# A change to a kernel

A Trainium2 kernel in Tile. Each change is traced through the code before it is run; then its result is given, and at the end why.

## The inputs

From the reference program:

~~~python
D_MODEL = 1024
BATCH = 1
SEQ = 512
DEPTH = 1
GRID_W = 64
CTX_LEN = 256
N_HEADS = 16
Q_RANK = 256
KV_RANK = 128
NOPE_DIM = 64
ROPE_DIM = 32
V_DIM = 64
ROPE_THETA = 10000.0
Q_BLOCK = 128
ATTN_SCALE = (NOPE_DIM + ROPE_DIM) ** -0.5
CONV_CH = D_MODEL
CONV_WIDTH = 31
CONV_HALF = CONV_WIDTH // 2
P_HEADS = 8
N_KEYS = 128
N_EXPERTS = N_KEYS * N_KEYS
P_DK = 256
P_TOPK = 16
P_CHUNK = 128
EPS = 1e-6
OFF_Q = 0
OFF_KV = Q_RANK
OFF_CONV = Q_RANK + KV_RANK + ROPE_DIM
OFF_GATE = OFF_CONV + 2 * CONV_CH
N_IN = OFF_GATE + 2 * D_MODEL
kernel_name = "hybrid_mla_conformer_peer_dit_layer"
_drawn_inputs = setup_inputs
def setup_inputs(seed: int = 0) -> dict:
    key = jax.random.key(seed)
    ks = jax.random.split(key, 30)
    nrm = lambda k, s, sc: jax.random.normal(k, s, jnp.float32) * sc
    D = D_MODEL
    return {
        "x": nrm(ks[0], (BATCH, SEQ, D), 1.0),
        "c": nrm(ks[1], (BATCH, D), 1.0),
        "ctx": nrm(ks[2], (BATCH, CTX_LEN, D), 1.0),
        "c_ctx": nrm(ks[3], (D,), 1.0),
        "w_mod": nrm(ks[4], (DEPTH, D, 6 * D), 0.5 * D ** -0.5),
        "b_mod": nrm(ks[5], (DEPTH, 6 * D), 0.01),
        "norm1_g": 1.0 + nrm(ks[6], (DEPTH, D), 0.02),
        "norm2_g": 1.0 + nrm(ks[7], (DEPTH, D), 0.02),
        "w_in": nrm(ks[8], (DEPTH, D, N_IN), D ** -0.5),
        "q_norm_g": 1.0 + nrm(ks[9], (DEPTH, Q_RANK), 0.02),
        "w_uq": nrm(ks[10], (DEPTH, Q_RANK, N_HEADS * (NOPE_DIM + ROPE_DIM)), Q_RANK ** -0.5),
        "kv_norm_g": 1.0 + nrm(ks[11], (DEPTH, KV_RANK), 0.02),
        "w_ukv": nrm(ks[12], (DEPTH, KV_RANK, N_HEADS * (NOPE_DIM + V_DIM)), KV_RANK ** -0.5),
        "w_o_mla": nrm(ks[13], (DEPTH, N_HEADS * V_DIM, D), (N_HEADS * V_DIM) ** -0.5),
        "conv_w": nrm(ks[14], (DEPTH, CONV_WIDTH, CONV_CH), CONV_WIDTH ** -0.5),
        "conv_b": nrm(ks[15], (DEPTH, CONV_CH), 0.01),
        "conv_ln_g": 1.0 + nrm(ks[16], (DEPTH, CONV_CH), 0.02),
        "conv_ln_b": nrm(ks[17], (DEPTH, CONV_CH), 0.01),
        "w_pw": nrm(ks[18], (DEPTH, CONV_CH, D), CONV_CH ** -0.5),
        "w_out": nrm(ks[19], (DEPTH, D, D), D ** -0.5),
        "w_pq": nrm(ks[20], (DEPTH, D, P_HEADS * P_DK), D ** -0.5),
        "sub_keys": nrm(ks[21], (DEPTH, P_HEADS, 2, N_KEYS, P_DK // 2), (P_DK // 2) ** -0.5),
        "u_experts": nrm(ks[22], (DEPTH, N_EXPERTS, D), D ** -0.5),
        "v_experts": nrm(ks[23], (DEPTH, N_EXPERTS, D), 1.0),
        "final_g": 1.0 + nrm(ks[24], (D,), 0.02),
    }
def setup_inputs(seed=0):
    import zlib
    import numpy as np
    out = dict(_drawn_inputs(seed))
    spreads = {}
    factors = {'ctx': 3.87,
     'norm1_g': 6.29,
     'q_norm_g': 8.0,
     'kv_norm_g': 8.0,
     'conv_b': 39.854,
     'conv_ln_g': 30.17,
     'conv_ln_b': 52.531,
     'final_g': 7.959,
     'norm2_g': 4.624}
    for name, (base, spread) in spreads.items():
        noise = np.random.default_rng([zlib.crc32(name.encode()), seed]).standard_normal(out[name].shape)
        drawn = base * np.exp(spread * noise) if base else spread * noise
        out[name] = __import__('jax').numpy.asarray(drawn.astype(out[name].dtype))
    for name, factor in factors.items():
        out[name] = (out[name] * factor).astype(out[name].dtype)
    return out
~~~

## The kernel

This version passes the check below.

~~~python
from contextlib import ExitStack
import numpy as np
import concourse.bass as bass
import concourse.tile as tile
from concourse import mybir
from concourse._compat import with_exitstack
F32 = mybir.dt.float32
BF16 = mybir.dt.bfloat16
F32R = mybir.dt.float32r
I32 = mybir.dt.int32
U32 = mybir.dt.uint32
AF = mybir.ActivationFunctionType
ALU = mybir.AluOpType
AX = mybir.AxisListType
PSUM = bass.MemoryType.PSUM
P = 128
D = 1024
KC = 8
SEQ = 512
CTX = 256
NKV = SEQ + CTX
NT = SEQ // P
NH = 16
NOPE = 64
ROPE = 32
HD = NOPE + ROPE
QR = 256
KVR = 128
W = 31
HALF = W // 2
PH = 8
TOPK = 16
NSLOT = PH * TOPK
EPS = 1e-6
SCALE = HD ** -0.5
NEG = -3.0e38
NCAND = 3 * TOPK + (TOPK - 3) * 4
RAW, PARTS, GPB, PTB, DPARTS = 3, 6, 6, 2, 4
RATE = dict(attn=3.5, first=0.01, merge=6, out=2, route=6, scatter=0.4, dense=4.1)
GP = 1
PSTEP, MODSTEP = 4, 2
PIECES, POFF = 1, 1
QPOS = (0, 0, 0)
GATES, GOFF, GSTEP = 4, 3, 6
LATE, N0, NU = 6, 0, 48
GROUPS = [[0, 1], [2, 3]]
GT = 2 * P
TB = 16
CB = 8
KEPT = (12,)
@with_exitstack
def tile_layer(ctx, tc, a, out):
    nc = tc.nc
    te, ve, se, ge, sy = nc.tensor, nc.vector, nc.scalar, nc.gpsimd, nc.sync
    consts = ctx.enter_context(tc.tile_pool(name="consts", bufs=1))
    dram = ctx.enter_context(tc.tile_pool(name="dram", bufs=1, space=bass.MemoryType.DRAM))
    wp = ctx.enter_context(tc.tile_pool(name="wp", bufs=1))
    k4 = ctx.enter_context(tc.tile_pool(name="k4", bufs=14))
    sp = ctx.enter_context(tc.tile_pool(name="sp", bufs=1))
    early = ctx.enter_context(ExitStack())
    ep = early.enter_context(tc.tile_pool(name="ep", bufs=1, side="right"))
    psA = ctx.enter_context(tc.tile_pool(name="psA", bufs=2, space=PSUM))
    psB = ctx.enter_context(tc.tile_pool(name="psB", bufs=2, space=PSUM))
    psV = ctx.enter_context(tc.tile_pool(name="psV", bufs=1, space=PSUM))
    def ps2():
        return psA.tile([P, 1024], F32, name="ps2")
    def ps1():
        return psB.tile([P, 512], F32, name="ps1")
    def big(name, dt=F32):
        return k4.tile([P, D], dt, name=name, tag="k4")
    turn = {"split": False, "w": -1}
    def wtile(name):
        turn["w"] = 0 if turn["split"] else (turn["w"] + 1) % (RAW + PARTS)
        if turn["w"] < RAW:
            return wp.tile([P, D], F32, name=name, tag="w", bufs=RAW)
        return wp.tile([P, D], F32, name=name, tag="wp", bufs=PARTS)
    def two(raw, alloc):
        h, l = alloc(), alloc()
        se.copy(h, raw)
        ve.tensor_sub(l, raw, h)
        return h, l
    def parts(raw):
        return two(raw, lambda: wp.tile([P, D], F32R, name="wp", tag="wp", bufs=PARTS))
    def wload(src, i, k=KC):
        raw = wtile("wt")
        sy.dma_start(raw, src[i])
        return tuple(t.rearrange("p (k c) -> p k c", k=k) for t in (parts(raw) if turn["split"] else (raw,)))
    def at(x, *i):
        return tuple(t[(slice(None),) + i] for t in x)
    def mm3(o, w, x, start, stop):
        if len(w) == 1:
            te.matmul(o, w[0], x[0], start=start, stop=stop)
            return
        te.matmul(o, w[0], x[0], start=start, stop=False)
        te.matmul(o, w[0], x[1], start=False, stop=False)
        te.matmul(o, w[1], x[0], start=False, stop=stop)
    ident = consts.tile([P, P], F32)
    sy.dma_start(ident, a["ident"])
    cols = consts.tile([P, 44], F32)
    sy.dma_start(cols, a["cols"])
    n1g, cvb, lng, lnb = (cols[:, 8 * i:8 * i + 8] for i in range(4))
    qng, kvg = cols[:, 32:34], cols[:, 34:35]
    ve.tensor_scalar(qng, qng, SCALE, None, op0=ALU.mult)
    eps_t = consts.tile([P, 1], F32)
    ve.memset(eps_t, EPS)
    ones = consts.tile([P, P], F32)
    ve.memset(ones, 1.0)
    hb = [ep.tile([P, KC, GT], F32, name=f"hb{i}") for i in range(2)]
    hh = tuple(t.bitcast(F32R) for t in hb)
    ckvT = ep.tile([P, NKV], F32)
    KT = [[ep.tile([P if j else HD, NKV], F32, name=f"KT{i}{j}") for j in range(2)] for i in range(2)]
    rows = dram.tile([4, D], F32, name="rows")
    x1d = dram.tile([NT, P, D], F32, name="x1d")
    hTd = dram.tile([P, KC, GT], F32, name="hTd")
    yd = dram.tile([P, KC, GT], F32, name="yd")
    G1R, B2R, A2R, G2R = range(4)
    A1 = consts.tile([P, 2, KC], F32)
    B1 = consts.tile([P, 2, KC], F32)
    A2 = consts.tile([P, KC], F32)
    B2 = consts.tile([P, KC], F32)
    rope = consts.tile([P, NT, 2, 4, 8], F32)
    ccz = consts.tile([P, KC, 32], F32)
    def rstd_of(ss, n, tag="rs"):
        r = sp.tile([P, ss.shape[1]], F32, name=tag, tag=tag, bufs=2)
        se.activation(r, ss, AF.Sqrt, bias=eps_t, scale=1.0 / n)
        ve.reciprocal(r, r)
        return r
    def squares(x, acc):
        scr = sp.tile([P, D], BF16, name="scr", tag="sgm", bufs=2)
        se.activation(scr[:, :x.shape[1]], x, AF.Square, accum_out=acc)
    def mod_part(r, k, ps):
        for hf in range(2):
            wt = wtile("wm")
            sy.dma_start(wt, a["wmod"][r, k, :, hf])
            for j in range(2):
                c = 2 * hf + j
                te.matmul(ps[32 * c:32 * c + 32], ccz[:, k], wt[:, 512 * j:512 * j + 512],
                          start=k == 0, stop=k == KC - 1, tile_position=(0, 32 * c))
    def mod_bias(r):
        modr = sp.tile([P, 512], F32, name="modr", tag="c2", bufs=2)
        sy.dma_start(modr, a["bm"][:, r])
        return modr
    def mod_end(r, ps, modr=None):
        modr = modr or mod_bias(r)
        ve.tensor_add(modr, ps, modr)
        if r == 2:
            ng = sp.tile([P, 512], F32, name="ng", tag="c2", bufs=2)
            sy.dma_start(ng, a["n2r"])
            ve.scalar_tensor_tensor(modr[0:64], modr[0:64], 1.0, ng[0:64], op0=ALU.add, op1=ALU.mult)
        if r:
            pT = ps1()
            for b in range(4):
                te.transpose(pT[:, b * P:(b + 1) * P], modr[:, b * P:(b + 1) * P], ident)
            for j in range(2):
                v = pT.rearrange("p (b q) -> p b q", b=4)[:, :, (64 if r == 1 else 0) + 32 * j]
                ve.tensor_copy((B2 if r == 1 else A2)[:, 4 * j:4 * j + 4], v)
            sy.dma_start(rows[2 * r - 2:2 * r].rearrange("v (j c) -> (v j) c", j=2), modr[0::32])
        return modr
    def row(q, t):
        sy.dma_start(t, (a["fg"] if q is None else rows[q]).partition_broadcast(P))
        return t
    def conv_in(y):
        def piece(m):
            glu = cvb_.tile([P, SEQ + 2 * HALF], F32, name="glu")
            ve.memset(glu[:, 0:HALF], 0.0)
            ve.memset(glu[:, SEQ + HALF:], 0.0)
            wg = wload(a["w_cg"], m)
            wa = wload(a["w_ca"], m)
            pg = ps1()
            pa = ps1()
            for o, w in ((pg, wg), (pa, wa)):
                for g, x in enumerate((hh, h2nd)):
                    for k in range(KC):
                        mm3(o[:, g * GT:(g + 1) * GT], at(w, k), at(x, k), k == 0, k == KC - 1)
            sg = sp.tile([P, SEQ], F32, name="sg", tag="c2", bufs=2)
            se.activation(sg, pg, AF.Sigmoid)
            ve.tensor_mul(glu[:, HALF:HALF + SEQ], pa, sg)
            yo = cvb_.tile([P, SEQ], F32, name="yo")
            se.activation(yo, glu[:, 0:SEQ], AF.Identity, bias=cvb[:, m:m + 1], scale=cvw[:, m, 0:1])
            for w in range(1, W - 1):
                ve.scalar_tensor_tensor(yo, glu[:, w:w + SEQ], cvw[:, m, w:w + 1], yo, op0=ALU.mult, op1=ALU.add)
            for o, c in ((y[:, m], slice(0, GT)), (yo[:, GT:], slice(GT, SEQ))):
                ve.scalar_tensor_tensor(o, glu[:, W - 1 + c.start:W - 1 + c.stop], cvw[:, m, W - 1:W], yo[:, c],
                                       op0=ALU.mult, op1=ALU.add)
            sy.dma_start(yd[:, m], yo[:, GT:])
        return [lambda m=m: piece(m) for m in range(KC)]
    def conv_norm(y):
        raw = [big("sT").rearrange("p (k t) -> p k t", k=4) for _ in range(2)]
        pm = ps2()
        for k in range(KC):
            te.matmul(pm[:, :GT], ones, y[:, k], start=k == 0, stop=k == KC - 1)
        mu = sp.tile([P, GT], F32, name="mu", tag="mu", bufs=2)
        se.mul(mu, pm[:, :GT], 1.0 / D)
        for q in range(2):
            yv = y[:, 4 * q:4 * q + 4]
            ve.tensor_sub(yv, yv, mu[:, None, :].to_broadcast([P, 4, GT]))
            se.activation(raw[q], yv, AF.Square)
        pv = ps2()
        for k in range(KC):
            te.matmul(pv[:, :GT], ones, raw[k // 4][:, k % 4], start=k == 0, stop=k == KC - 1)
        rd = sp.tile([P, GT], F32, name="rd", tag="mu", bufs=2)
        se.activation(rd, pv[:, :GT], AF.Sqrt, bias=eps_t, scale=1.0 / D)
        ve.reciprocal(rd, rd)
        hi, lo = [], []
        for q in range(2):
            yv = y[:, 4 * q:4 * q + 4]
            ve.tensor_mul(yv, yv, rd[:, None, :].to_broadcast([P, 4, GT]))
            for j in range(4):
                k = 4 * q + j
                se.activation(yv[:, j] if turn["split"] else raw[q][:, j], yv[:, j], AF.Silu, bias=lnb[:, k:k + 1], scale=lng[:, k:k + 1])
            if turn["split"]:
                h, l = two(yv, lambda: big("sp", F32R).rearrange("p (k t) -> p k t", k=4))
                hi.append(h)
                lo.append(l)
        return (hi, lo) if turn["split"] else (raw,)
    lc = ctx.enter_context(tc.tile_pool(name="lc", bufs=1))
    cvw = lc.tile([P, KC, W], F32)
    iota = lc.tile([P, P], F32)
    Wz = [lc.tile([P, 4, 63], F32, name=f"Wz{i}") for i in range(2)]
    for z in Wz:
        ge.memset(z, 0.0)
    conv = ctx.enter_context(ExitStack())
    cva = conv.enter_context(tc.tile_pool(name="cva", bufs=1))
    h2nd = tuple(cva.tile([P, KC, GT], F32R, name=f"h2nd{i}") for i in range(2))
    cvb_ = conv.enter_context(tc.tile_pool(name="cvb", bufs=2))
    y = ep.tile([P, KC, GT], F32, name="y", tag="y")
    pieces = conv_in(y)
    xs = []
    for i in range(6):
        t = big(f"x{i}")
        sy.dma_start(t, a["x"][i * P:(i + 1) * P] if i < NT else a["ctx"][(i - NT) * P:(i - NT + 1) * P])
        xs.append(t)
    with tc.tile_pool(name="tmp0", bufs=1) as t0:
        cc = t0.tile([P, KC, 2], F32)
        sy.dma_start(cc, a["cc"])
        ve.memset(ccz, 0.0)
        se.activation(ccz[:, :, 0:2], cc, AF.Silu)
        ss6 = t0.tile([P, 6], F32)
        for i in range(6):
            squares(xs[i], ss6[:, i:i + 1])
        rs6 = rstd_of(ss6, D)
        hT = [[big("hT").rearrange("p (k t) -> p k t", k=4) for _ in range(2)] for _ in range(2)]
        hcT = [big("hcT").rearrange("p (k t) -> p k t", k=4) for _ in range(2)]
        wkv = t0.tile([P, KC, KVR + ROPE], F32)
        kvn = t0.tile([P, 6, KVR + ROPE], F32)
        krp = t0.tile([P, 6, 3, ROPE], F32)
        sskv = t0.tile([P, 6], F32)
        ve.memset(krp, 0.0)
        ps = psV.tile([P, D], F32, name="acc")
        for k in range(KC):
            mod_part(0, k, ps[:, :512])
            if k == 4:
                modr = mod_bias(0)
        turn["split"] = True
        for i in range(6):
            ve.tensor_scalar(xs[i], xs[i], rs6[:, i:i + 1], None, op0=ALU.mult)
            pt = ps2()
            for k in range(KC):
                te.transpose(pt[:, k * P:(k + 1) * P], xs[i][:, k * P:(k + 1) * P], ident)
            o = [t[:, :, (i % 2) * P:(i % 2 + 1) * P] for t in (hT[i // 2] if i < NT else hcT)]
            ptv = pt.rearrange("p (k t) -> p k t", k=KC)
            ve.tensor_copy(o[0], ptv[:, :4])
            se.copy(o[1], ptv[:, 4:])
        sy.dma_start(cvw, a["cvw"])
        modr = mod_end(0, ps[:, :512], modr)
        pT = ps1()
        for b in range(4):
            te.transpose(pT[:, b * P:(b + 1) * P], modr[:, b * P:(b + 1) * P], ident)
        pTv = pT.rearrange("p (b q) -> p b q", b=4)
        for m in range(2):
            for j in range(2):
                ve.tensor_copy(B1[:, m, 4 * j:4 * j + 4], pTv[:, :, 32 * j + m])
                ve.scalar_tensor_tensor(A1[:, m, 4 * j:4 * j + 4], pTv[:, :, 64 + 32 * j + m], 1.0,
                                        n1g[:, 4 * j:4 * j + 4], op0=ALU.add, op1=ALU.mult)
        def modulate(m, t, k):
            if k % 2:
                se.activation(t, t, AF.Identity, bias=B1[:, m, k:k + 1], scale=A1[:, m, k:k + 1])
            else:
                ve.tensor_scalar(t, t, A1[:, m, k:k + 1], B1[:, m, k:k + 1], op0=ALU.mult, op1=ALU.add)
        for g, o in enumerate((hh, h2nd)):
            for q in range(2):
                ks = slice(4 * q, 4 * q + 4)
                v = hT[g][q]
                for k in range(4 * q, 4 * q + 4):
                    modulate(0, v[:, k % 4], k)
                se.copy(o[0][:, ks], v)
                ve.tensor_sub(o[1][:, ks], v, o[0][:, ks])
        for f in pieces[:1]:
            f()
        sy.dma_start(wkv, a["wkv"])
        sy.dma_start(rope, a["rope"])
        sy.dma_start(iota, a["iota"])
        for k in range(KC):
            modulate(1, hcT[k // 4][:, k % 4], k)
        for q in range(2):
            sy.dma_start(hTd[:, 4 * q:4 * q + 4], hT[1][q])
        for i in range(6):
            ps = ps1()
            for k in range(KC):
                l = (hT[i // 2] if i < NT else hcT)[k // 4][:, k % 4, (i % 2) * P:(i % 2 + 1) * P]
                te.matmul(ps[:, :KVR + ROPE], l, wkv[:, k], start=k == 0, stop=k == KC - 1)
            ve.tensor_copy(kvn[:, i], ps[:, :KVR + ROPE])
            squares(kvn[:, i, :KVR], sskv[:, i:i + 1])
        rskv = rstd_of(sskv, KVR)
        tmpr = t0.tile([P, NT, 4, 2, 8], F32)
        kr = kvn[:, 0:NT, KVR:].rearrange("p n (s h f) -> p n s h f", s=2, h=2)
        kro = krp[:, 0:NT, 1].rearrange("p n (s h f) -> p n s h f", s=2, h=2)
        cs, sn = rope[:, :, 0, 0:2], rope[:, :, 1, 0:2]
        ve.tensor_mul(tmpr[:, :, 0], kr[:, :, :, 0], cs)
        ve.tensor_mul(tmpr[:, :, 1], kr[:, :, :, 1], sn)
        ve.tensor_mul(tmpr[:, :, 2], kr[:, :, :, 1], cs)
        ve.tensor_mul(tmpr[:, :, 3], kr[:, :, :, 0], sn)
        ve.tensor_sub(kro[:, :, :, 0], tmpr[:, :, 0], tmpr[:, :, 1])
        ve.tensor_add(kro[:, :, :, 1], tmpr[:, :, 2], tmpr[:, :, 3])
        ve.tensor_copy(krp[:, NT:, 1], kvn[:, NT:, KVR:])
        ve.tensor_copy(krp[:, :, 2], krp[:, :, 1])
        for i in range(6):
            ve.tensor_scalar(kvn[:, i, :KVR], kvn[:, i, :KVR], rskv[:, i:i + 1], None, op0=ALU.mult)
        pk = ps2()
        for i in range(6):
            te.transpose(pk[:, i * P:(i + 1) * P], kvn[:, i, :KVR], ident)
        ve.tensor_scalar(ckvT, pk[:, :NKV], kvg, None, op0=ALU.mult)
        pk2 = ps2()
        for i in range(6):
            te.transpose(pk2[:3 * ROPE, i * P:(i + 1) * P], krp[:, i].rearrange("p a b -> p (a b)"), ident)
        for i in range(2):
            ve.tensor_copy(KT[i][1][:NOPE], pk2[:NOPE, :NKV])
            se.copy(KT[i][0][NOPE:HD], pk2[NOPE:HD, :NKV])
    ep2 = early.enter_context(tc.tile_pool(name="ep2", bufs=1, side="right"))
    def queries(tiles, hx):
        cqT = sp.tile([P, 2, GT], F32, name="cqT", tag="sgm", bufs=2)
        QT = [[None, None] for _ in tiles]
        return QT, [lambda: query_in(tiles, hx, cqT)] + [lambda hf=hf: query_half(tiles, cqT, QT, hf) for hf in range(2)]
    def query_in(tiles, hx, cqT):
        wq = [wload(a["w_q"], i, 4) for i in range(2)]
        cqn = sp.tile([P, 2, QR], F32, name="cqn", tag="c2", bufs=2)
        ssq = sp.tile([P, 2], F32, name="ssq", tag="ssq")
        for i, t in enumerate(tiles):
            ps = ps1()
            ts = slice(i * P, (i + 1) * P)
            for k in range(KC):
                w = wq[k // 4]
                mm3(ps[:, :QR], at(hx, k, ts), at(w, k % 4), k == 0, k == KC - 1)
            ve.tensor_copy(cqn[:, i], ps[:, :QR])
            squares(cqn[:, i], ssq[:, i:i + 1])
        rs = rstd_of(ssq, QR)
        for i, t in enumerate(tiles):
            ve.tensor_scalar(cqn[:, i], cqn[:, i], rs[:, i:i + 1], None, op0=ALU.mult)
            pt = ps1()
            for c in range(2):
                te.transpose(pt[:, c * P:(c + 1) * P], cqn[:, i, c * P:(c + 1) * P], ident)
            for c in range(2):
                ve.tensor_scalar(cqT[:, c, i * P:(i + 1) * P], pt[:, c * P:(c + 1) * P], qng[:, c:c + 1], None,
                                 op0=ALU.mult)
    def query_half(tiles, cqT, QT, hf):
        qn = [big("qn") for _ in tiles]
        for b in range(2):
            w = wtile("wuq")
            sy.dma_start(w[:, :2 * 384], a["wuq"][2 * hf + b])
            w = w[:, :2 * 384].rearrange("p (k c) -> p k c", k=2)
            for i in range(2):
                ps = ps1()
                for c in range(2):
                    te.matmul(ps[:, :384], cqT[:, c, i * P:(i + 1) * P], w[:, c], start=c == 0, stop=c == 1)
                se.copy(qn[i][:, 384 * b:384 * b + 384], ps[:, :384])
        for i, t in enumerate(tiles):
            q = qn[i][:, :8 * HD].rearrange("p (a c) -> p a c", a=4)[:, :, NOPE:NOPE + 2 * ROPE]
            q = q.rearrange("p a (s d f) -> p a s d f", s=4, d=2)
            q1, q2 = q[:, :, :, 0], q[:, :, :, 1]
            cb = rope[:, t, 0][:, None].to_broadcast([P, 4, 4, 8])
            sb = rope[:, t, 1][:, None].to_broadcast([P, 4, 4, 8])
            tm = sp.tile([P, 4, 4, 4, 8], F32, name="rt", tag="c2", bufs=2)
            ve.tensor_mul(tm[:, 0], q1, cb)
            ve.tensor_mul(tm[:, 1], q2, sb)
            ve.tensor_mul(tm[:, 2], q2, cb)
            ve.tensor_mul(tm[:, 3], q1, sb)
            ve.tensor_sub(q1, tm[:, 0], tm[:, 1])
            ve.tensor_add(q2, tm[:, 2], tm[:, 3])
            qt = big("QT")
            pt = ps2()
            for h in range(8):
                c0 = (h // 2) * 2 * HD + (h % 2) * NOPE
                n = P if h % 2 else HD
                te.transpose(pt[:n, h * P:(h + 1) * P], qn[i][:, c0:c0 + n], ident)
            pv = pt.rearrange("p (a b t) -> p a b t", b=2, t=P)
            qv = qt.rearrange("p (a b t) -> p a b t", b=2, t=P)
            ve.tensor_copy(qv[:HD, :, 0], pv[:HD, :, 0])
            se.copy(qv[:, :, 1], pv[:, :, 1])
            QT[i][hf] = qt
    def attention(tiles, QT, fillers, wide=False):
        split = turn["split"]
        wk, wv = ((big if split else wtile)(n) for n in ("wkn", "wv"))
        sy.dma_start(wk, a["wkn"])
        sy.dma_start(wv, a["wv"])
        ah = [big("ah", F32R if split else F32).rearrange("p (k t) -> p k t", k=4) for _ in range(2)]
        if split:
            al = [big("al", F32R).rearrange("p (k t) -> p k t", k=4) for _ in range(2)]
        vvs = {}
        def keys(hp):
            kt2 = KT[hp % 2]
            for g in range(2):
                pk = ps1()
                c = slice(g * 384, (g + 1) * 384)
                te.matmul(pk[:, :384], wk[:, hp * P:(hp + 1) * P], ckvT[:, c], start=True, stop=True)
                se.copy(kt2[0][:NOPE, c], pk[:NOPE, :384])
                se.copy(kt2[1][NOPE:, c], pk[NOPE:, :384])
            vv = ep2.tile([P, NKV], F32, name="vv", tag="vv", bufs=2)
            for g in range(2):
                pv = ps1()
                for j in range(3):
                    kt = 3 * g + j
                    te.matmul(pv[:, j * P:(j + 1) * P], ckvT[:, kt * P:(kt + 1) * P], wv[:, hp * P:(hp + 1) * P],
                              start=True, stop=True)
                se.copy(vv[:, g * 384:(g + 1) * 384], pv[:, :384])
            vvs[hp] = vv
        def scores(h, i, st):
            ps = ps2()
            n = P if h % 2 else HD
            q = QT[i][h // 8][:n, (h % 8) * P:(h % 8 + 1) * P]
            kt = KT[h // 2 % 2][h % 2]
            for c0, c1 in ((0, 512), (512, NKV)):
                te.matmul(ps[:, c0:c1], q, kt[:, c0:c1], start=True, stop=True)
            mx = st[:, h % 2:h % 2 + 1]
            ve.tensor_reduce(mx, ps[:, :NKV], axis=AX.X, op=ALU.max, negate=True)
            pr = ep2.tile([P, NKV], F32, name="pr", tag="pr", bufs=2)
            se.activation(pr, ps[:, :NKV], AF.Exp, bias=mx, accum_out=st[:, 2 + h % 2:3 + h % 2])
            return pr
        def probs(pr):
            pt = psV.tile([P, D], F32, name="acc") if wide else ps2()
            for kt in range(6):
                te.transpose(pt[:, kt * P:(kt + 1) * P], pr[:, kt * P:(kt + 1) * P], ident)
            PT = ep2.tile([P, NKV], F32, name="PT", tag="PT", bufs=PTB)
            se.copy(PT, pt[:, :NKV])
            return PT
        def values(hp, i, PTs, st, af):
            vv = vvs[hp]
            rb = sp.tile([P, 2], F32, name="rb", tag="rb", bufs=2)
            ve.reciprocal(rb, st[:, 2:4])
            po = ps1()
            for h2 in range(2):
                te.matmul(po[64 * h2:64 * h2 + 64, P:2 * P], rb[:, h2:h2 + 1].to_broadcast([P, NOPE]), ident,
                          start=True, stop=True, tile_position=(0, 64 * h2))
            for kt in range(6):
                for h2 in range(2):
                    te.matmul(po[64 * h2:64 * h2 + 64, :P], vv[:, kt * P + 64 * h2:kt * P + 64 * h2 + 64],
                              PTs[h2][:, kt * P:(kt + 1) * P], start=kt == 0, stop=kt == 5,
                              tile_position=(0, 64 * h2))
            rt = sp.tile([P, P], F32, name="rt2", tag="rt2")
            se.copy(rt, po[:, P:2 * P])
            ve.tensor_mul(af[:, i * P:(i + 1) * P], rt, po[:, :P])
            if split and i == len(tiles) - 1:
                se.copy(ah[hp // 4][:, hp % 4], af)
                ve.tensor_sub(al[hp // 4][:, hp % 4], af, ah[hp // 4][:, hp % 4])
        units = [(2 * hp + h2, i) for hp in range(NH // 2) for i in range(len(tiles)) for h2 in range(2)]
        pend, PTs, sts, afs = None, {}, {}, {}
        def finish(u, pr):
            h, i = u
            PTs[h, i] = probs(pr)
            if h % 2:
                values(h // 2, i, (PTs.pop((h - 1, i)), PTs.pop((h, i))), sts.pop((h // 2, i)), afs[h // 2])
        for n, (h, i) in enumerate(units):
            if h % 2 == 0:
                if i == 0:
                    keys(h // 2)
                    hp = h // 2
                    afs[hp] = sp.tile([P, GT], F32, name="af", tag="mu", bufs=2) if split else ah[hp // 4][:, hp % 4]
                sts[h // 2, i] = sp.tile([P, 4], F32, name="st", tag="st", bufs=4)
            cur = scores(h, i, sts[h // 2, i])
            if pend:
                finish(*pend)
            pend = ((h, i), cur)
            for f in fillers.get(n, ()):
                f()
            beside("attn")
        finish(*pend)
        return (ah, al) if split else (ah,)
    def gate(c, hv, sg):
        pg = ps1()
        for j, n in enumerate(("w_ga", "w_gc")):
            w = wload(a[n], c)
            for k in range(KC):
                mm3(pg[:, j * GT:(j + 1) * GT], at(w, k), hv[k], k == 0, k == KC - 1)
        se.activation(sg, pg, AF.Sigmoid)
    def merge(tiles, hx, aT, normed, steps=(), ready={}):
        split = turn["split"]
        m = [[big("mT", F32R if split else F32).rearrange("p (k t) -> p k t", k=4) for _ in range(2)]
             for _ in range(1 + split)]
        hv = [at(hx, k, slice(0, GT)) for k in range(KC)]
        av, mv = ([tuple(t[k // 4][:, k % 4] for t in x) for k in range(KC)] for x in (aT, m))
        sv = None
        for c in range(KC):
            sg = ready.get(c)
            if sg is None:
                sg = sp.tile([P, 2 * GT], F32, name="sgm", tag="sgm", bufs=2)
                gate(c, hv, sg)
            py = ps1()
            for j, (n, x) in enumerate((("w_o", av), ("w_pw", sv))):
                w = wload(a[n], c)
                if j == 1 and c == 0:
                    sT = normed()
                    sv = x = [tuple(t[k // 4][:, k % 4] for t in sT) for k in range(KC)]
                for k in range(KC):
                    mm3(py[:, j * GT:(j + 1) * GT], at(w, k), x[k], k == 0, k == KC - 1)
            ve.tensor_mul(sg, py, sg)
            o = sg[:, :GT] if split else mv[c][0]
            ve.tensor_add(o, sg[:, :GT], sg[:, GT:])
            if split:
                se.copy(mv[c][0], o)
                ve.tensor_sub(mv[c][1], o, mv[c][0])
            for f in steps[c:c + 1]:
                f()
            beside("merge")
        x1 = [big("x1") for _ in tiles]
        for i, t in enumerate(tiles):
            sy.dma_start(x1[i], a["x"][t * P:(t + 1) * P])
        g1 = row(G1R, big("g1"))
        pss = [ps2() for _ in tiles]
        for k in range(KC):
            w = wload(a["w_out"], k, 1)
            for i in range(2):
                for hf in range(2):
                    sl = slice(512 * hf, 512 * hf + 512)
                    mm3(pss[i][:, sl], at(mv[k], slice(i * P, (i + 1) * P)), at(w, 0, sl), k == 0, k == KC - 1)
            beside("out")
        for i, t in enumerate(tiles):
            tm = big("xo")
            ve.tensor_mul(tm, pss[i], g1)
            ve.tensor_add(x1[i], x1[i], tm)
            if t in GROUPS[0]:
                sy.dma_start(x1d[t], x1[i])
        return x1
    def norm2(tiles, x1, natural):
        if natural:
            ra, rb = row(A2R, big("A2")), row(B2R, big("B2"))
        cols = [big("h2T").rearrange("p (k t) -> p k t", k=4) for _ in range(2)]
        h2 = []
        for i, t in enumerate(tiles):
            o = slice(i * P, (i + 1) * P)
            ss = sp.tile([P, 1], F32, name="ss1", tag="ss1", bufs=2)
            squares(x1[i], ss)
            rs = rstd_of(ss, D)
            h = big("h2")
            if natural:
                ve.scalar_tensor_tensor(h, x1[i], rs, ra, op0=ALU.mult, op1=ALU.mult)
                ve.tensor_add(h, h, rb)
            else:
                ve.tensor_scalar(h, x1[i], rs, None, op0=ALU.mult)
            pt = ps2()
            for k in range(KC):
                te.transpose(pt[:, k * P:(k + 1) * P], h[:, k * P:(k + 1) * P], ident)
            if natural:
                pv = pt.rearrange("p (k t) -> p k t", k=KC)
                ve.tensor_copy(cols[0][:, :, o], pv[:, :4])
                se.copy(cols[1][:, :, o], pv[:, 4:])
            else:
                for k in range(KC):
                    c, sl = cols[k // 4][:, k % 4, o], slice(k * P, (k + 1) * P)
                    if k % 2:
                        se.activation(c, pt[:, sl], AF.Identity, bias=B2[:, k:k + 1], scale=A2[:, k:k + 1])
                    else:
                        ve.tensor_scalar(c, pt[:, sl], A2[:, k:k + 1], B2[:, k:k + 1], op0=ALU.mult, op1=ALU.add)
            h2.append(h)
        hl = []
        if not natural:
            for q in range(2):
                hi = big("h2hi", F32R).rearrange("p (k t) -> p k t", k=4)
                lo = big("h2lo", F32R).rearrange("p (k t) -> p k t", k=4)
                se.copy(hi, cols[q])
                ve.tensor_sub(lo, cols[q], hi)
                hl += [(hi[:, j], lo[:, j]) for j in range(4)]
        return h2, [(cols[k // 4][:, k % 4],) for k in range(KC)], hl
    def top16(vals, idx, src, tmp):
        ve.max(vals[:, 0:8], src)
        ve.max_index(idx[:, 0:8], vals[:, 0:8], src)
        ve.match_replace(tmp, vals[:, 0:8], src, NEG)
        ve.max(vals[:, 8:16], tmp)
        ve.max_index(idx[:, 8:16], vals[:, 8:16], tmp)
    def key_scores(h, qT, subT, sc):
        pss = ps1()
        for p in range(2):
            hp = 2 * h + p
            te.matmul(pss[:, p * P:(p + 1) * P], qT[p],
                      subT[hp // 8][:, (hp % 8) * P:(hp % 8 + 1) * P], start=True, stop=True)
        se.copy(sc, pss[:, :2 * P].rearrange("p (a b) -> p a b", a=2))
    def choose(h, sc, r):
        sl = slice(h * TOPK, (h + 1) * TOPK)
        gt, ee = r["gt"], r["ee"][:, :, sl]
        st = sp.tile([P, 2, TOPK], F32, name="stop", tag="stop", bufs=2)
        it = sp.tile([P, 2, TOPK], U32, name="itop", tag="itop", bufs=2)
        tmp = sp.tile([P, P], F32, name="tk", tag="tk", bufs=2)
        for p in range(2):
            top16(st[:, p], it[:, p], sc[:, p], tmp)
        cand = sp.tile([P, NCAND], F32, name="cand", tag="cand", bufs=2)
        for a0, a1, n, o in ((0, 3, TOPK, 0), (3, TOPK, 4, 3 * TOPK)):
            v = cand[:, o:o + (a1 - a0) * n].rearrange("p (a b) -> p a b", b=n)
            ve.tensor_tensor(v, st[:, 0, a0:a1, None].to_broadcast([P, a1 - a0, n]),
                             st[:, 1, None, :n].to_broadcast([P, a1 - a0, n]), op=ALU.add)
        ci = sp.tile([P, 6, TOPK], U32, name="ci", tag="ci", bufs=2)
        j = ci[:, 0]
        top16(gt[:, h], j, cand, tmp[:, :NCAND])
        ve.tensor_single_scalar(ci[:, 1], j, 4, op=ALU.logical_shift_right)
        ve.tensor_single_scalar(ci[:, 2], j, 2, op=ALU.logical_shift_right)
        ve.scalar_tensor_tensor(ci[:, 4], ci[:, 2], 9.0, ci[:, 1], op0=ALU.subtract, op1=ALU.max)
        ve.tensor_scalar(ci[:, 3], j, 48.0, 12.0, op0=ALU.is_lt, op1=ALU.mult)
        ve.tensor_single_scalar(ci[:, 3], ci[:, 3], 3, op=ALU.bitwise_or)
        ve.tensor_tensor(ci[:, 5], j, ci[:, 3], op=ALU.bitwise_and)
        itf = sp.tile([P, 2, TOPK], BF16, name="itf", tag="itf", bufs=2)
        ve.tensor_copy(itf, it)
        eq = sp.tile([P, 2, 16, 16], BF16, name="eq", tag="c2", bufs=2)
        ve.tensor_tensor(eq, ci[:, 4:6, :, None].to_broadcast([P, 2, 16, 16]),
                         iota[:, None, None, :TOPK].to_broadcast([P, 2, 16, 16]), op=ALU.is_equal)
        ve.tensor_tensor(eq, eq, itf[:, :, None, :].to_broadcast([P, 2, 16, 16]), op=ALU.mult)
        ve.tensor_reduce(ee, eq, axis=AX.X, op=ALU.add)
        if r["h2"] is not None:
            ve.scalar_tensor_tensor(r["ef"][:, sl], ee[:, 0], float(P), ee[:, 1], op0=ALU.mult, op1=ALU.add)
            ve.tensor_copy(r["ei"][:, sl], r["ef"][:, sl])
    def gates(gt):
        mx = sp.tile([P, PH], F32, name="mx", tag="mx", bufs=2)
        ve.tensor_copy(mx, gt[:, :, 0])
        ve.tensor_sub(gt, gt, mx[:, :, None].to_broadcast([P, PH, TOPK]))
        se.activation(gt, gt, AF.Exp)
        ve.tensor_reduce(mx, gt, axis=AX.X, op=ALU.add)
        ve.reciprocal(mx, mx)
        ve.tensor_mul(gt, gt, mx[:, :, None].to_broadcast([P, PH, TOPK]))
    def expert_in(r, s):
        g = gp.tile([P, D], F32, name="g", tag="g")
        ge.indirect_dma_start(out=g, out_offset=None, in_=a["u"],
                              in_offset=bass.IndirectOffsetOnAxis(ap=r["ei"][:, s:s + 1], axis=0))
        scr = sp.tile([P, D], BF16, name="scu", tag="scu")
        ve.scalar_tensor_tensor(scr, g, 1.0, r["h2"], op0=ALU.mult, op1=ALU.mult, accum_out=r["act"][:, s:s + 1])
    last = {}
    def finish(acc, t, alloc, x1=None):
        o = alloc("o")
        if x1 is None:
            x1 = alloc("x1r")
            sy.dma_start(x1, x1d[t])
        ve.tensor_mul(o, acc, last["g2"])
        ve.tensor_add(o, o, x1)
        ss = sp.tile([P, 1], F32, name="ssf", tag="ssf", bufs=2)
        se.activation(x1, o, AF.Square, accum_out=ss)
        rs = rstd_of(ss, D, "rsf")
        ve.scalar_tensor_tensor(o, o, rs, last["fg"], op0=ALU.mult, op1=ALU.mult)
        sy.dma_start(out[t * P:(t + 1) * P], o)
    def expert_mid(r, turned=True):
        se.activation(r["act"], r["act"], AF.Gelu)
        ve.tensor_mul(r["act"], r["act"], r["gt"].rearrange("p a b -> p (a b)"))
        if not turned:
            return
        pt = ps1()
        te.transpose(pt[:, :P], r["act"], ident)
        te.transpose(pt[:, P:2 * P], r["ef"], ident)
        r["wT"] = sp.tile([P, P], F32, name="wT", tag="wT", bufs=2)
        ve.tensor_copy(r["wT"], pt[:, :P])
        r["iT"] = sp.tile([P, P], I32, name="iT", tag="iT", bufs=2)
        ve.tensor_copy(r["iT"], pt[:, P:2 * P])
    def expert_out(r, i):
        if i == 0:
            r["acc"] = psV.tile([P, D], F32, name="acc")
        acc = r["acc"]
        z = Wz[i % 2]
        ve.tensor_copy(z[:, :, 31], r["wT"][:, i::32])
        gs = []
        for j in range(4):
            tk = 32 * j + i
            g = gp.tile([P, D], F32, name="g", tag="g")
            ge.indirect_dma_start(out=g, out_offset=None, in_=a["v"],
                                  in_offset=bass.IndirectOffsetOnAxis(ap=r["iT"][:, tk:tk + 1], axis=0))
            gs.append(g)
        for c in range(2):
            for j in range(4):
                te.matmul(acc[32 * j:32 * j + 32, 512 * c:512 * c + 512], z[:, j, 31 - i:63 - i],
                          gs[j][:, 512 * c:512 * c + 512], start=i == 0, stop=i == 31,
                          tile_position=(0, 32 * j))
        if i == 31:
            finish(acc, r["t"], lambda n: gp.tile([P, D], F32, name=n, tag="g"))
    def expert_sum(r, s):
        if s == 0:
            r["sum"] = big("vsum")
        g = gp.tile([P, D], F32, name="g", tag="g")
        ge.indirect_dma_start(out=g, out_offset=None, in_=a["v"],
                              in_offset=bass.IndirectOffsetOnAxis(ap=r["ei"][:, s:s + 1], axis=0))
        w = r["act"][:, s:s + 1]
        if s == 0:
            ve.tensor_scalar(r["sum"], g, w, None, op0=ALU.mult)
        else:
            ve.scalar_tensor_tensor(r["sum"], g, w, r["sum"], op0=ALU.mult, op1=ALU.add)
        if s == NSLOT - 1:
            finish(r["sum"], r["t"], lambda n: gp.tile([P, D], F32, name=n, tag="g"))
    def gathers(res):
        q, r = res
        todo = [(1, expert_in, q, s) for s in range(NSLOT)]
        todo.append((0, expert_mid, q))
        us = [(1, expert_in, r, s) for s in range(NSLOT)]
        vs = [(4, expert_out, q, i) for i in range(32 - LATE)]
        todo += vs[:N0]
        vs = vs[N0:]
        todo += us[:NU] + vs + us[NU:]
        todo.append((0, expert_mid, r, False))
        todo += [(4, expert_out, q, i) for i in range(32 - LATE, 32)]
        todo += [(1, expert_sum, r, s) for s in range(NSLOT)]
        return iter(todo)
    peer = {"it": None, "due": 0.0}
    def beside(where):
        if peer["it"] is None:
            return
        peer["due"] += RATE[where]
        while peer["due"] > 0:
            u = next(peer["it"], None)
            if u is None:
                peer["it"] = None
                return
            u[1](*u[2:])
            peer["due"] -= u[0]
    def scatter_gates(res, Gd, Gk):
        NB = P // TB
        for i, r in enumerate(res):
            pt = ps1()
            for q, src in enumerate((r["ee"][:, 0], r["ee"][:, 1], r["gt"].rearrange("p a b -> p (a b)"))):
                te.transpose(pt[:, q * P:(q + 1) * P], src, ident)
            tT = sp.tile([P, 3, P], F32, name="tT", tag="c2", bufs=2)
            ve.tensor_copy(tT.rearrange("p a b -> p (a b)"), pt[:, :3 * P])
            for b in range(NB):
                gb = dn.tile([P, P, TB], F32, name="gb", tag="gr", bufs=2)
                for u in range(TB // 4):
                    t0 = b * TB + 4 * u
                    pg = ps1()
                    A = dn.tile([P, 4, P], F32, name="ohA", tag="oh", bufs=2)
                    C = dn.tile([P, 4, P], F32, name="ohC", tag="oc", bufs=2)
                    ve.tensor_tensor(A, iota[:, None, :].to_broadcast([P, 4, P]),
                                     tT[:, 1, t0:t0 + 4, None].to_broadcast([P, 4, P]), op=ALU.is_equal)
                    for v in range(4):
                        e1, gate = tT[:, 0, t0 + v:t0 + v + 1], tT[:, 2, t0 + v:t0 + v + 1]
                        (ge if v < GP else ve).tensor_scalar(C[:, v], iota, e1, gate, op0=ALU.is_equal, op1=ALU.mult)
                        te.matmul(pg[:, v * P:(v + 1) * P], A[:, v], C[:, v], start=True, stop=True)
                    se.copy(gb[:, :, 4 * u:4 * u + 4], pg.rearrange("p (v e) -> p e v", v=4))
                    beside("scatter")
                c0 = 0
                for g, n in zip(Gk, KEPT):
                    se.copy(g[:, :, i * NB + b], gb[:, c0:c0 + n])
                    c0 += n
                sy.dma_start(Gd[:, i * NB + b], gb[:, c0:])
    def split(src, c, name):
        raw = wtile(name) if name == "u" else big(name)
        sy.dma_start(raw, src[c])
        return parts(raw) if name == "u" else two(raw, lambda: dn.tile([P, D], F32R, name=name, tag="vp", bufs=DPARTS))
    def dense(res, h2T, Gd, Gk):
        NB = GT // TB
        accs = [ps2() for _ in res]
        nk = sum(KEPT)
        G = dict(enumerate(g[:, j] for g, n in zip(Gk, KEPT) for j in range(n)))
        def left(q):
            c0 = 2 * q - nk
            if c0 >= 0 and c0 % CB == 0:
                n = min(CB, P - nk - c0)
                gr = dn.tile([P, NB, CB, TB], F32, name="gr", tag="gr", bufs=2)
                sy.dma_start(gr[:, :, :n], Gd[:, :, c0:c0 + n])
                for j in range(n):
                    G[2 * q + j] = gr[:, :, j]
            ph = ps1()
            for j in range(2):
                uh, ul = split(a["ut"], 2 * q + j, "u")
                for k in range(KC):
                    sl = slice(k * P, (k + 1) * P)
                    mm3(ph[:, j * GT:(j + 1) * GT], (uh[:, sl], ul[:, sl]), h2T[k], k == 0, k == KC - 1)
            w = dn.tile([P, 2 * GT], F32, name="hw", tag="oh", bufs=2)
            se.activation(w, ph, AF.Gelu)
            for j in range(2):
                wv = w[:, j * GT:(j + 1) * GT].rearrange("p (b t) -> p b t", t=TB)
                ve.tensor_mul(wv, wv, G.pop(2 * q + j))
            tags = iter(("oc", "ol"))
            return two(w, lambda: dn.tile([P, 2 * GT], F32R, name="wp", tag=next(tags), bufs=2))
        def right(q, w):
            for j in range(2):
                c = 2 * q + j
                v = split(a["v3"], c, "v")
                for i in range(len(res)):
                    ti = slice(j * GT + i * P, j * GT + (i + 1) * P)
                    for d in range(2):
                        sl = slice(512 * d, 512 * d + 512)
                        mm3(accs[i][:, sl], (w[0][:, ti], w[1][:, ti]), (v[0][:, sl], v[1][:, sl]),
                            c == 0, c == P - 1)
        prev = left(0)
        last.update(g2=row(G2R, big("g2")), fg=row(None, big("fg")))
        for q in range(1, P // 2 + 1):
            cur = left(q) if q < P // 2 else None
            right(q - 1, prev)
            beside("dense")
            prev = cur
        while peer["it"] is not None:
            beside("dense")
        for i, r in enumerate(res):
            finish(accs[i], r["t"], big, r["x1"])
    def mod_fillers():
        held = {}
        def part(r, k):
            if k == 0:
                held[r] = psV.tile([P, D], F32, name="acc")
            mod_part(r, k, held[r][:, :512])
            if k == KC - 1:
                mod_end(r, held[r][:, :512])
        return [lambda r=r, k=k: part(r, k) for r in (1, 2) for k in range(KC)]
    def back(tiles, x1, natural):
        h2, h2T, parted = norm2(tiles, x1, natural)
        res = []
        for i, t in enumerate(tiles):
            r = dict(t=t, h2=h2[i] if natural else None, x1=x1[i])
            r["gt"] = sp.tile([P, PH, TOPK], F32, name="gt", tag="gt", bufs=4)
            r["ee"] = sp.tile([P, 2, NSLOT], F32, name="ee", tag="ee", bufs=2)
            if natural:
                r["ef"] = sp.tile([P, NSLOT], F32, name="ef", tag="ef", bufs=2)
                r["ei"] = sp.tile([P, NSLOT], I32, name="ei", tag="ei", bufs=2)
                r["act"] = sp.tile([P, NSLOT], F32, name="act", tag="act", bufs=2)
            res.append(r)
        return res, h2T, parted
    def route(res, h2T, now=2, steps={}):
        subT = [big("sub0"), big("sub1")]
        for j in range(2):
            sy.dma_start(subT[j], a["subT"][j])
        if now == 1:
            kept = [big("qk").rearrange("p (h a b) -> p h a b", h=4, a=2) for _ in range(2)]
        def pick(h, r, q):
            sc = sp.tile([P, 2, P], F32, name="sc", tag="sc", bufs=2)
            key_scores(h, [q[:, p] for p in range(2)], subT, sc)
            choose(h, sc, r)
        for h in range(PH):
            for f in steps.get(h, ()):
                f()
            pq = ps1()
            for p in range(2):
                w = wload(a["w_pq"], 2 * h + p)
                for k in range(KC):
                    mm3(pq[:, p * GT:(p + 1) * GT], at(w, k), h2T[k], k == 0, k == KC - 1)
            pv = pq.rearrange("p (a b) -> p a b", a=2)
            qT = sp.tile([P, 2, now * P], F32, name="qT", tag="sgm", bufs=2)
            se.copy(qT, pv[:, :, :now * P])
            if now == 1:
                se.copy(kept[h // 4][:, h % 4], pv[:, :, P:])
            for i, r in enumerate(res[:now]):
                pick(h, r, qT[:, :, i * P:(i + 1) * P])
            beside("route" if now == 2 else "first")
        for r in res[:now]:
            gates(r["gt"])
        if now == 1:
            return [lambda h=h: pick(h, res[1], kept[h // 4][:, h % 4]) for h in range(PH)] + \
                [lambda: gates(res[1]["gt"])]
    mf = mod_fillers()
    QT, qsteps = queries(GROUPS[0], hh)
    for f in qsteps:
        f()
    for f in pieces[1:PIECES]:
        f()
    fill = {}
    for q, f in enumerate(mf):
        fill.setdefault(int(q * MODSTEP), []).append(f)
    for q, f in enumerate(pieces[PIECES:]):
        fill.setdefault(int(POFF + q * PSTEP), []).append(f)
    ready = {}
    def gate_ahead(c):
        if c % 2 == 0:
            ready["t"] = big("sg")
        ready[c] = ready["t"][:, c % 2 * 2 * GT:(c % 2 + 1) * 2 * GT]
        gate(c, [at(hh, k) for k in range(KC)], ready[c])
    for c in range(GATES):
        fill.setdefault(int(GOFF + c * GSTEP), []).append(lambda c=c: gate_ahead(c))
    aT = attention(GROUPS[0], QT, fill)
    conv.close()
    gp = ctx.enter_context(tc.tile_pool(name="gp", bufs=GPB))
    x1 = merge(GROUPS[0], hh, aT, lambda: conv_norm(y), ready=ready)
    turn["split"] = False
    sy.dma_start(hb[0], hTd)
    y = ep.tile([P, KC, GT], F32, name="y", tag="y")
    sy.dma_start(y, yd)
    QT, qsteps = queries(GROUPS[1], hb[:1])
    qat = {}
    for q, f in zip(QPOS, qsteps):
        qat.setdefault(q, []).append(f)
    for f in qat.get(-1, ()):
        f()
    res, h2T, _ = back(GROUPS[0], x1, True)
    peer["it"] = gathers(res)
    later = route(res, h2T, 1, qat)
    sT = conv_norm(y)
    aT = attention(GROUPS[1], QT, {}, True)
    x1 = merge(GROUPS[1], hb[:1], aT, lambda: sT, later)
    later[-1]()
    full, h2T, parted = back(GROUPS[1], x1, False)
    early.close()
    dn = ctx.enter_context(tc.tile_pool(name="dn", bufs=1, side="right"))
    Gd = dram.tile([P, GT // TB, P - sum(KEPT), TB], F32, name="Gd")
    route(full, h2T)
    Gk = [(dn.tile([P, n * GT], F32, name="gk") if n > 4 else big("gk")).rearrange("p (e b t) -> p e b t", b=GT // TB, t=TB)
          for n in KEPT]
    scatter_gates(full, Gd, Gk)
    turn["split"] = True
    dense(full, parted, Gd, Gk)
def _chunks(w, c):
    k, n = w.shape
    return w.reshape(k // P, P, n // c, c).transpose(2, 1, 0, 3).reshape(n // c, P, (k // P) * c)
def _col(v):
    return v.reshape(-1, P).T
def prepare(i):
    f = {k: np.asarray(v) for k, v in i.items()}
    g = lambda n: f[n][0]
    o = {}
    o["x"] = f["x"][0]
    o["ctx"] = f["ctx"][0]
    o["cc"] = np.stack([_col(f["c"][0]), _col(f["c_ctx"])], axis=2)
    wm = g("w_mod")
    o["wmod"] = wm.reshape(KC, P, 3, 2, 1024).transpose(2, 0, 1, 3, 4)
    bm = np.zeros((P, 3, 512), np.float32)
    for r in range(3):
        for j in range(4):
            bm[32 * j, r] = g("b_mod")[2048 * r + 512 * j:2048 * r + 512 * j + 512]
    bm[1::32] = bm[0::32]
    o["bm"] = bm
    o["ident"] = np.eye(P, dtype=np.float32)
    cols = np.zeros((P, 44), np.float32)
    for q, n in enumerate(("norm1_g", "conv_b", "conv_ln_g", "conv_ln_b")):
        cols[:, 8 * q:8 * q + 8] = _col(g(n))
    cols[:, 32:34] = _col(g("q_norm_g"))
    cols[:, 34:35] = _col(g("kv_norm_g"))
    o["cols"] = cols
    n2 = np.zeros((P, 512), np.float32)
    n2[0], n2[32] = g("norm2_g")[:512], g("norm2_g")[512:]
    o["n2r"] = n2
    o["fg"] = f["final_g"]
    rows = np.repeat(np.arange(SEQ // 64), 64)
    col = np.tile(np.arange(64), SEQ // 64)
    freq = np.float32(10000.0) ** (-np.arange(8, dtype=np.float32) / np.float32(8))
    ang = np.stack([rows[:, None] * freq, col[:, None] * freq], axis=1).astype(np.float32)
    cs = np.stack([np.cos(ang), np.sin(ang)], axis=1).astype(np.float32)
    o["rope"] = np.tile(cs.reshape(NT, P, 2, 2, 8).transpose(1, 0, 2, 3, 4), (1, 1, 1, 2, 1))
    wi = g("w_in")
    o["w_q"] = wi[:, :QR].reshape(2, 4, P, QR).transpose(0, 2, 1, 3).reshape(2, P, D)
    o["wkv"] = _chunks(wi[:, QR:QR + KVR + ROPE], KVR + ROPE)[0].reshape(P, KC, KVR + ROPE)
    c0 = QR + KVR + ROPE
    for q, n in enumerate(("w_ca", "w_cg", "w_ga", "w_gc")):
        o[n] = _chunks(wi[:, c0 + q * D:c0 + (q + 1) * D], P)
    uq = g("w_uq").reshape(QR, NH // 2, 2, HD)
    uq = np.concatenate([uq[:, :, 0], uq[:, :, 1, NOPE:], uq[:, :, 1, :NOPE]], axis=2)
    o["wuq"] = uq.reshape(2, P, 4, 384).transpose(2, 1, 0, 3).reshape(4, P, 768)
    wk = g("w_ukv").reshape(KVR, NH, 2, NOPE)
    o["wkn"] = wk[:, :, 0].reshape(KVR, NH * NOPE)
    o["wv"] = wk[:, :, 1].reshape(KVR, NH * NOPE)
    o["w_o"] = _chunks(g("w_o_mla"), P)
    o["w_pw"] = _chunks(g("w_pw"), P)
    o["w_out"] = g("w_out").reshape(KC, P, D)
    o["w_pq"] = _chunks(g("w_pq"), P)
    o["subT"] = g("sub_keys").reshape(2, 8, P, P).transpose(0, 3, 1, 2).reshape(2, P, D)
    o["cvw"] = g("conv_w").reshape(W, KC, P).transpose(2, 1, 0)
    o["iota"] = np.tile(np.arange(P, dtype=np.float32), (P, 1))
    o["u"] = g("u_experts")
    o["v"] = g("v_experts")
    o["ut"] = o["u"].reshape(P, P, KC, P).transpose(0, 3, 2, 1).reshape(P, P, D)
    o["v3"] = o["v"].reshape(P, P, D)
    return {k: np.ascontiguousarray(v, dtype=np.float32) for k, v in o.items()}
def kernel(**inputs):
    import concourse.bacc as _bacc
    from concourse.bass_utils import run_bass_kernel_spmd as _run
    arrays = prepare(inputs)
    nc = _bacc.Bacc("TRN2", target_bir_lowering=False, num_devices=1)
    aps, maps = {}, {}
    for n, v in arrays.items():
        maps[f"in_{n}_dram"] = v
        aps[n] = nc.dram_tensor(f"in_{n}_dram", v.shape, F32, kind="ExternalInput").ap()
    out = nc.dram_tensor("out_0_dram", (SEQ, D), F32, kind="ExternalOutput").ap()
    with tile.TileContext(nc) as tc:
        tile_layer(tc, aps, out)
    r = _run(nc, [maps], core_ids=[0])
    return r.results[0]["out_0_dram"].reshape(1, SEQ, D)
~~~

## The check

Each version is built for the chip and then run in the instruction-level simulator with its race detector on. The run must end, and the outputs must be finite and agree with the reference within bounds. A version can fail by a data race, a semaphore race, a deadlock, NaN or inf, wrong values, a read of memory that it has not written, or a refusal by the build. The simulator fills memory that was never written with NaN and refuses most reads of bytes that still belong to an earlier tile. Tile gives a tile its slot at its first write; tiles of one tag take their slots in the order in which the code first writes them, while other ready work may be reordered; a deadlock over slots is found when the kernel is built.

## Change 1, to the kernel above

~~~diff
--- before.py
+++ after.py
@@ -794,10 +794,21 @@
         held = {}
         def part(r, k):
             if k == 0:
-                held[r] = psV.tile([P, D], F32, name="acc")
-            mod_part(r, k, held[r][:, :512])
+                held[r] = [big("msum") for _ in range(2)]
+            for hf, m in enumerate(held[r]):
+                wt = wtile("wm")
+                sy.dma_start(wt, a["wmod"][r, k, :, hf])
+                w = ccz[:, k, 0:1]
+                if k == 0:
+                    ge.tensor_scalar(m, wt, w, None, op0=ALU.mult)
+                else:
+                    ge.scalar_tensor_tensor(m, wt, w, m, op0=ALU.mult, op1=ALU.add)
             if k == KC - 1:
-                mod_end(r, held[r][:, :512])
+                ps = psV.tile([P, D], F32, name="acc")
+                for c in range(4):
+                    te.matmul(ps[32 * c:32 * c + 32, :512], ones[:, :32], held[r][c // 2][:, c % 2 * 512:c % 2 * 512 + 512],
+                              start=True, stop=True, tile_position=(0, 32 * c))
+                mod_end(r, ps[:, :512])
         return [lambda r=r, k=k: part(r, k) for r in (1, 2) for k in range(KC)]
     def back(tiles, x1, natural):
         h2, h2T, parted = norm2(tiles, x1, natural)
~~~

### Trace

1. The diff has one file and one hunk, inside `part(r, k)` of `mod_fillers`.
   - `held[r]` was one PSUM tile of `psV`, tag `acc`. It becomes two SBUF tiles `big("msum")`, [128, 1024] F32, pool tag `k4` (14 slots).
   - `mod_part(...)` is replaced by two loads `wtile("wm")` per call and a GpSimd `tensor_scalar` (k = 0) or `scalar_tensor_tensor` (k > 0) into the two tiles.
   - At `k == KC - 1`, `psV` tile `acc` is taken, and four matmuls with `ones[:, :32]` write partitions 32c..32c+31, columns 0..511. `mod_end` follows as before.
   - The r = 0 path in the `tmp0` block still calls `mod_part` and is untouched.

2. Are the values the same? Before, `ps[32c + q, n] = sum over k, p of ccz[p, k, q] * wmod[r, k, p, hf, 512j + n]` with c = 2hf + j.
   - Now `held[r][hf][p, :]` sums `wt * ccz[:, k, 0:1]` over k. At k = 0 it is the plain product, so no unwritten byte is read. At k = 1 it is `(wt * w) + m`, and likewise through k = 7.
   - The matmul computes `lhsT.T @ rhs` with a stationary operand of all ones, so each of the 32 output rows holds the sum over p.
   - c = 0, 1, 2, 3 read `held[r][0][:, 0:512]`, `[0][:, 512:1024]`, `[1][:, 0:512]`, `[1][:, 512:1024]`. The split `c // 2`, `c % 2` equals hf, j. Row 32c therefore matches.

3. Other rows change: row 32c+1 used to hold the `c_ctx` product and rows 32c+2..31 held zero; now all equal row 32c. Does anything read them for r = 1 or 2?
   - `modr[0::32]` goes to `rows`, which takes rows 0, 32, 64, 96.
   - The transposed read takes columns `(64 if r == 1 else 0) + 32 * j`, that is 64, 96 or 0, 32.
   - For r = 2, `modr[0:64]` is multiplied by `ng[0:64]`, where `n2r` is zero outside rows 0 and 32. The result is finite.
   - The `c_ctx` row matters only in the r = 0 block (`32 * j + m`), which keeps the old code. No consumer sees the difference.

4. Is column 0 of `ccz` the right vector? `o["cc"]` stacks `c` first and `c_ctx` second on axis 2, and `se.activation(ccz[:, :, 0:2], cc, AF.Silu)` writes both before any filler. `ccz[:, k, 0:1]` is [128, 1] F32 in SBUF, a per-partition scalar. The chunk k row p matches `wmod`'s reshape `(KC, P, ...)` and `_col`'s `(-1, P).T`. This closes.

5. Operand legality on GpSimd. The Trainium skill's PSUM page says GpSimd cannot touch PSUM. Here `m` is from `k4`, `wt` from `wp`, `w` from `consts`: all SBUF, all F32. `tensor_scalar` with a pointer scalar is already issued on this engine by `(ge if v < GP else ve).tensor_scalar(C[:, v], iota, e1, gate, ...)`. `scalar_tensor_tensor` is new for `ge`; two SBUF tensors plus a pointer scalar with mult and add are ordinary elementwise work. The Trainium skill does not say whether GpSimd carries this particular opcode, so a remainder of build risk stays here.

6. In-place update: `m` is output and third input with the same access pattern, so each element is read at its own address before being written, and each core keeps to its own 16 partitions. Successive GpSimd steps on `m` are a read after write inside one tile, which Tile orders from its access history. The four matmuls read `m` written by GpSimd; Tile places that cross-engine wait too. No manual semaphore was in the removed block.

7. Tag `w`: during `attention(GROUPS[0], ...)` `turn["split"]` is True, so `wtile` gives w = 0 every time and tag `w` with 3 slots, as `mod_part` got. Each `wm` tile is now released by one GpSimd instruction. That instruction needs `wt`, `ccz` and `m`, all produced earlier in code order. Could GpSimd sit behind something later? Earlier `ge` work is `ge.memset(z, 0.0)` on `Wz`; the indirect DMAs come in `gathers`, after this attention. The slot wait always ends.

8. Tag `k4`, 14 slots, is the real question: do two more live tiles block? The fillers run at units n = 2q: r = 1 at n = 0..14, r = 2 at n = 16..30, out of 32 units.
   - At n = 0: `wk`, `wv` (2), four `QT` tiles (4), then msum (2) = 8. The `qn`, `hT`, `hcT` and `xs` tiles have had their last use before in code order.
   - n = 3: `gate_ahead(0)` adds one `sg`: 9. When the second tile of hp = 0 is finished, `ah[0]` and `al[0]` are written: 11.
   - n = 14: r = 1 ends, its two tiles are released after the ones matmuls. n = 15: `gate_ahead(2)` adds the second `sg`: 11 - 2 + 1 = 10.
   - n = 16: r = 2 msum: 12. At hp = 4's finish, near n = 20, `ah[1]` and `al[1]`: 14, and the two `QT[i][0]` tiles are done after h = 7, which gives 12.
   - Last, n = 30: r = 2 releases its pair.
   
   Even without the `QT` release the count is 14, so no first write waits on a later instruction.

9. The releases in step 8 need the k = 7 chain to finish: `psV` has one slot `acc`. The r = 0 accumulator's last read is in `mod_end(0, ...)`, long before. r = 1's `acc` is first written at n = 14 and read by `ve.tensor_add(modr, ps, modr)` there; r = 2's follows at n = 30. `attention` with `wide=False` takes `ps2()` in `probs`, not `acc`. The `modr`/`ng` pair in tag `c2` keeps its order. No cycle.

10. After attention, `merge` and `conv_norm` see the same `k4` load as before, since msum is dead by n = 30. SBUF size does not grow because the tag is shared.

11. PSUM writes: the four matmuls target 32-partition quadrants 0..3 of bank columns 0..511 with `start=True, stop=True` and `tile_position=(0, 32 * c)`. Per the Trainium skill on PSUM, the start flag clears bits only over the written quadrants of the bank, so the four do not disturb each other. All have row position 0 with K = 128, so no different row tiles meet in one bank. Output is 512 fp32, one bank. `tensor_add` reads rows 0..127, and all four quadrants are written first.

12. `ones` is memset at the start, [128, 128] F32; `ones[:, :32]` and the F32 moving operand match in dtype, as in `conv_norm`. The summation order changes, in fp32, so rounding differs slightly. That may shift a near tie in routing, but the size is ordinary fp32 noise.

13. Weighing: values, slots, PSUM quadrants and reads all close. The riskiest new access is the held msum pair in `k4`, closed by the peak of 14 against `bufs=14` with `QT[i][0]` free by then. The remaining doubt is `ge.scalar_tensor_tensor` as an instruction on that engine, a build refusal if anything. The forecast is a pass.

Verdict before the run: it passes the check (chance of passing: 85 in 100).

### Result

The version was refused by the build.

~~~text
ValueError: I-1077: Engine Pool is invalid for TensorScalarPtr instruction. Must be DVE. A scalar_tensor_tensor runs only on the Vector engine (DVE), and the compiler refuses the program. Use nc.vector.scalar_tensor_tensor
  line 876, in tile_layer: aT = attention(GROUPS[0], QT, fill)
  line 473, in attention: f()
  line 812, in <lambda>: return [lambda r=r, k=k: part(r, k) for r in (1, 2) for k in range(KC)]
  line 805, in part: ge.scalar_tensor_tensor(m, wt, w, m, op0=ALU.mult, op1=ALU.add)
~~~

## Trying a fix

Step 5 left this open: whether GpSimd takes `ge.scalar_tensor_tensor`. I-1077 refuses Pool for TensorScalarPtr, allowing DVE alone, at line 805, the accumulate for k > 0. The repair keeps it on GpSimd as `tensor_scalar`, passed at k = 0, then a `tensor_tensor` add. No other line calls it on `ge`.

~~~diff
--- before.py
+++ after.py
@@ -803,5 +803,6 @@
                     ge.tensor_scalar(m, wt, w, None, op0=ALU.mult)
                 else:
-                    ge.scalar_tensor_tensor(m, wt, w, m, op0=ALU.mult, op1=ALU.add)
+                    ge.tensor_scalar(wt, wt, w, None, op0=ALU.mult)
+                    ge.tensor_tensor(m, wt, m, op=ALU.add)
             if k == KC - 1:
                 ps = psV.tile([P, D], F32, name="acc")
~~~

The refused instruction is gone, and both replacements are SBUF elementwise forms. The product overwrites `wt`, which nothing else reads, and Tile orders the add after it. No tile is added: `k4` peaks at 14 of 14 even if no `QT` tile is released. What remains is a later fault hidden by the refusal, or a near tie in routing moved by fp32 rounding. A pass is likely. Chance of passing: 86 in 100.

The patched version passed the check.

The run confirms that GpSimd takes the `tensor_scalar` and `tensor_tensor` pair, with outputs inside the bounds; the patched version was not run on a chip. The patch cures the fault for the check. It keeps the accumulate on GpSimd and gives up the single instruction: each accumulate for k > 0 is now two, with the product stored in `wt` between them. No other printed line needs mending.

## Why change 1 failed

The rule that decides the case comes from the build's message: this opcode belongs to the Vector engine alone. An engine's acceptance of one elementwise instruction says nothing of another that takes the same operands.

Before the change these lines were safe because `mod_part` did the sum over k in matmuls, and every `scalar_tensor_tensor` in the kernel was issued on `ve`. The build stopped at the second call of `part`, so the refused version showed nothing about its values, slots or ordering; the patched version's run tested those.

On a chip. The build refuses this version, so no program exists and nothing reaches a chip.

The trace in hindsight. Step 5 went wrong at "two SBUF tensors plus a pointer scalar with mult and add are ordinary elementwise work". It inferred legality from the operands and from `tensor_scalar` being accepted, and step 13 left the gap as a small doubt under a pass. Listing the kernel's `ge` calls would have raised its weight: `memset`, `tensor_scalar` and `indirect_dma_start`, while every `scalar_tensor_tensor` is on `ve`. A pair of GpSimd instructions, as in the patched version, was open from the start.

Step 13's "peak of 14" is also wrong against step 8's own events. `QT[i][0]` serves heads 0 to 7, units 0 to 15, so two tiles are free before `ah[1]` and `al[1]` are first written at n = 20. The peak is 12 of 14 slots. Step 8's 12 at n = 16 counts the same two tiles, so 10 are live there.

To carry over. When a change moves an elementwise operation to GpSimd, check that exact instruction on that engine. SBUF operands and an accepted `tensor_scalar` do not make `scalar_tensor_tensor` legal there.
